# A change to a kernel

A Trainium2 kernel in Tile for eight cores. Each change is traced through the code before it is run; then its result is given, and at the end why.

## The reference

~~~python
import jax, jax.numpy as jnp
from jax import lax
import numpy as np
D_MODEL = 1024
BATCH = 1
SEQ = 1024
DEPTH = 1
N_META = 16
GLA_HEADS = 4
GLA_DK = D_MODEL // 2
GLA_DV = D_MODEL
GLA_DKH = GLA_DK // GLA_HEADS
GLA_DVH = GLA_DV // GLA_HEADS
GLA_RANK = 16
GATE_TAU = 16.0
CHUNK = 64
META_PAD = CHUNK - N_META
CONF_CH = D_MODEL
CONF_K = 31
D_FF = 2816
FFN_K = 3
IN_WIDTHS = (GLA_DK, GLA_DK, GLA_DV, GLA_DV, GLA_RANK, 2 * CONF_CH, D_MODEL, D_MODEL)
N_IN = sum(IN_WIDTHS)
RMS_EPS = 1e-6
LN_EPS = 1e-5
kernel_name = "gla_conformer_gated_hybrid_block"
def split_points(widths):
    pts, acc = [], 0
    for w in widths[:-1]:
        acc += w
        pts.append(acc)
    return pts
def rms_norm(x, g):
    xf = x.astype(jnp.float32)
    y = xf * lax.rsqrt(jnp.mean(xf * xf, axis=-1, keepdims=True) + RMS_EPS)
    return (y * g.astype(jnp.float32)).astype(x.dtype)
def layer_norm(x, g, b):
    xf = x.astype(jnp.float32)
    mu = jnp.mean(xf, axis=-1, keepdims=True)
    var = jnp.mean(jnp.square(xf - mu), axis=-1, keepdims=True)
    y = (xf - mu) * lax.rsqrt(var + LN_EPS)
    return (y * g.astype(jnp.float32) + b.astype(jnp.float32)).astype(x.dtype)
def causal_dwconv(x, w, b):
    K, C = w.shape
    out = lax.conv_general_dilated(
        x, w[:, None, :].astype(x.dtype), window_strides=(1,), padding=[(K - 1, 0)],
        dimension_numbers=("NWC", "WIO", "NWC"), feature_group_count=C)
    return out + b.astype(x.dtype)
def gla_chunked(q, k, v, log_a):
    out_dtype = v.dtype
    q, k, v, log_a = (t.astype(jnp.float32) for t in (q, k, v, log_a))
    B, H, T, dk = q.shape
    dv = v.shape[-1]
    n = T // CHUNK
    def to_chunks(t):
        return jnp.moveaxis(t.reshape(B, H, n, CHUNK, t.shape[-1]), 2, 0)
    qc, kc, vc, ac = (to_chunks(t) for t in (q, k, v, log_a))
    mask = jnp.tril(jnp.ones((CHUNK, CHUNK), dtype=bool))[:, :, None]
    def step(S, inp):
        qi, ki, vi, ai = inp
        b = jnp.cumsum(ai, axis=-2)
        b_last = b[..., -1:, :]
        o_inter = jnp.einsum('bhck,bhkv->bhcv', qi * jnp.exp(b), S)
        diff = b[..., :, None, :] - b[..., None, :, :]
        decay = jnp.where(mask, jnp.exp(jnp.where(mask, diff, 0.0)), 0.0)
        scores = jnp.einsum('bhik,bhjk,bhijk->bhij', qi, ki, decay)
        o = o_inter + jnp.einsum('bhij,bhjv->bhiv', scores, vi)
        S_new = S * jnp.exp(b_last)[..., 0, :, None] + jnp.einsum(
            'bhck,bhcv->bhkv', ki * jnp.exp(b_last - b), vi)
        return S_new, o
    S0 = jnp.zeros((B, H, dk, dv), jnp.float32)
    _, oc = lax.scan(step, S0, (qc, kc, vc, ac))
    return jnp.moveaxis(oc, 0, 2).reshape(B, H, T, dv).astype(out_dtype)
def setup_float32(seed: int = 0) -> dict:
    key = jax.random.key(0)
    ks = jax.random.split(key, 24)
    nrm = lambda k, shape, s: jax.random.normal(k, shape, jnp.float32) * s
    return {
        "x": nrm(ks[0], (BATCH, SEQ, D_MODEL), 1.0),
        "meta_tokens": nrm(ks[1], (N_META, D_MODEL), 1.0),
        "norm_mix_g": 1.0 + nrm(ks[2], (DEPTH, D_MODEL), 0.02),
        "w_in": nrm(ks[3], (DEPTH, D_MODEL, N_IN), D_MODEL ** -0.5),
        "w_alpha_up": nrm(ks[4], (DEPTH, GLA_RANK, GLA_DK), GLA_RANK ** -0.5),
        "b_alpha": nrm(ks[5], (DEPTH, GLA_DK), 0.1),
        "gla_norm_g": 1.0 + nrm(ks[6], (DEPTH, GLA_DV), 0.02),
        "w_gla_o": nrm(ks[7], (DEPTH, GLA_DV, D_MODEL), GLA_DV ** -0.5),
        "conf_dw_w": nrm(ks[8], (DEPTH, CONF_K, CONF_CH), CONF_K ** -0.5),
        "conf_dw_b": nrm(ks[9], (DEPTH, CONF_CH), 0.02),
        "conf_ln_g": 1.0 + nrm(ks[10], (DEPTH, CONF_CH), 0.02),
        "conf_ln_b": nrm(ks[11], (DEPTH, CONF_CH), 0.02),
        "w_conf_o": nrm(ks[12], (DEPTH, CONF_CH, D_MODEL), CONF_CH ** -0.5),
        "w_out": nrm(ks[13], (DEPTH, D_MODEL, D_MODEL), D_MODEL ** -0.5),
        "norm_ffn_g": 1.0 + nrm(ks[14], (DEPTH, D_MODEL), 0.02),
        "w_up": nrm(ks[15], (DEPTH, D_MODEL, 2 * D_FF), D_MODEL ** -0.5),
        "ffn_dw_w": nrm(ks[16], (DEPTH, FFN_K, D_FF), FFN_K ** -0.5),
        "ffn_dw_b": nrm(ks[17], (DEPTH, D_FF), 0.02),
        "w_down": nrm(ks[18], (DEPTH, D_FF, D_MODEL), D_FF ** -0.5),
        "final_norm_g": 1.0 + nrm(ks[19], (D_MODEL,), 0.02),
    }
def reference_float32(x, meta_tokens, norm_mix_g, w_in, w_alpha_up, b_alpha, gla_norm_g, w_gla_o,
              conf_dw_w, conf_dw_b, conf_ln_g, conf_ln_b, w_conf_o, w_out, norm_ffn_g,
              w_up, ffn_dw_w, ffn_dw_b, w_down, final_norm_g):
    B, S, D = x.shape
    L = S + N_META
    meta = jnp.broadcast_to(meta_tokens[None].astype(x.dtype), (B, N_META, D))
    h = jnp.concatenate([meta, x], axis=1)
    pts = split_points(IN_WIDTHS)
    seq_pad = [(0, 0), (0, 0), (META_PAD, 0), (0, 0)]
    def heads(t):
        return t.reshape(B, L, GLA_HEADS, -1).transpose(0, 2, 1, 3)
    for l in range(DEPTH):
        u = rms_norm(h, norm_mix_g[l])
        proj = u @ w_in[l]
        q, k, v, r, a_lr, c_in, g_gla, g_conf = jnp.split(proj, pts, axis=-1)
        log_a = jax.nn.log_sigmoid(
            (a_lr @ w_alpha_up[l] + b_alpha[l]).astype(jnp.float32)) / GATE_TAU
        qh = jnp.pad(heads(q) * (GLA_DKH ** -0.5), seq_pad)
        kh = jnp.pad(heads(k), seq_pad)
        vh = jnp.pad(heads(v), seq_pad)
        ah = jnp.pad(heads(log_a), seq_pad)
        o = gla_chunked(qh, kh, vh, ah)[:, :, META_PAD:]
        o = rms_norm(o.transpose(0, 2, 1, 3), gla_norm_g[l].reshape(GLA_HEADS, GLA_DVH))
        o = o.reshape(B, L, GLA_DV) * jax.nn.silu(r)
        br_gla = o @ w_gla_o[l]
        c1, c2 = jnp.split(c_in, 2, axis=-1)
        c = c1 * jax.nn.sigmoid(c2)
        c = causal_dwconv(c, conf_dw_w[l], conf_dw_b[l])
        c = layer_norm(c, conf_ln_g[l], conf_ln_b[l])
        br_conf = jax.nn.silu(c) @ w_conf_o[l]
        merged = jax.nn.sigmoid(g_gla) * br_gla + jax.nn.sigmoid(g_conf) * br_conf
        h = h + merged @ w_out[l]
        u = rms_norm(h, norm_ffn_g[l])
        a, bv = jnp.split(u @ w_up[l], 2, axis=-1)
        a = causal_dwconv(a, ffn_dw_w[l], ffn_dw_b[l])
        h = h + (jax.nn.silu(a) * bv) @ w_down[l]
    h = rms_norm(h, final_norm_g)
    return h[:, N_META:]
_drawn_inputs = setup_float32
def setup_float32(seed=0):
    import zlib
    import numpy as np
    out = dict(_drawn_inputs(seed))
    spreads = {}
    factors = {'norm_mix_g': 3.497,
     'b_alpha': 3.729,
     'gla_norm_g': 8.0,
     'conf_dw_b': 19.407,
     'conf_ln_g': 59.064,
     'conf_ln_b': 64.0,
     'norm_ffn_g': 12.124,
     'ffn_dw_b': 16.78,
     'final_norm_g': 8.046}
    for name, (base, spread) in spreads.items():
        noise = np.random.default_rng([zlib.crc32(name.encode()), seed]).standard_normal(out[name].shape)
        drawn = base * np.exp(spread * noise) if base else spread * noise
        out[name] = __import__('jax').numpy.asarray(drawn.astype(out[name].dtype))
    for name, factor in factors.items():
        out[name] = (out[name] * factor).astype(out[name].dtype)
    return out
def setup_inputs():
    return {k: jnp.asarray(v).astype(jnp.bfloat16) for k, v in setup_float32(0).items()}
def reference(**inputs):
    out = reference_float32(**{k: v.astype(jnp.float32) for k, v in inputs.items()})
    return jax.tree.map(lambda v: v.astype(jnp.bfloat16), out)
~~~

## The kernel

This version passes the check below.

~~~python
import contextlib
import concourse.bass as bass
from concourse import mybir
BF = mybir.dt.bfloat16
F32 = mybir.dt.float32
AF = mybir.ActivationFunctionType
OP = mybir.AluOpType
PSUM = bass.MemoryType.PSUM
def input_shard_spec():
    return {
        "w_alpha_up": (None, None, ("core_a", "core_b")),
        "b_alpha": (None, ("core_a", "core_b")),
        "conf_dw_w": (None, None, ("core_a", "core_b", "hbm")),
        "conf_dw_b": (None, ("core_a", "core_b", "hbm")),
    }
def kernel(tc, ins, outs):
    nc = tc.nc
    out = outs[0]
    groups = [list(range(8))]
    x = ins["x"][0]
    w_in = ins["w_in"][0]
    KT = 8
    L = 1040
    NT = 130
    HT = 65
    pid = nc.sync.partition_id()
    hd = nc.sync.snap(pid >> 1)
    def after(a, b, sync=False, why="order"):
        kind = mybir.DependencyClass.Sync if sync else mybir.DependencyClass.NoSync
        tc.add_manual_dep(a.ins, b.ins.name, mybir.DependencyInfo(kind, mybir.DependencyReason.DATA), reason=why)
    with contextlib.ExitStack() as es:
        const = es.enter_context(tc.tile_pool(name="const", bufs=1))
        work = es.enter_context(tc.tile_pool(name="work", bufs=2))
        wpool = es.enter_context(tc.tile_pool(name="wp", bufs=7))
        pmm = es.enter_context(tc.tile_pool(name="pmm", bufs=4, space=PSUM))
        ptp = es.enter_context(tc.tile_pool(name="ptp", bufs=2, space=PSUM))
        pacc = es.enter_context(tc.tile_pool(name="pacc", bufs=2, space=PSUM))
        dram = es.enter_context(tc.tile_pool(name="dram", bufs=1, space=bass.MemoryType.DRAM))
        def ps_mm(shape, name="mm"):
            return pmm.tile(shape, F32, tag="mm", name=name)
        xo = const.tile([128, 1024], BF, name="xo", tag="xo")
        nc.sync.dma_start(out=xo[:], in_=x[bass.ds(pid * 128, 128), :])
        meta_sb = const.tile([16, 1024], BF, name="meta_sb", tag="mx")
        vec0 = const.tile([8, 128], BF, name="vec0")
        wtp = const.tile([128, 8, KT, 128], BF, name="wtp", tag="wtp")
        wdma_tp = []
        held = []
        def tp_w(j, col):
            wdma_tp.append(nc.sync.dma_start(out=wtp[:, j], in_=w_in[:, bass.ds(col, 128)].rearrange("(k p) c -> p k c", p=128)))
            return wtp[:, j]
        nc.scalar.dma_start(out=vec0[:], in_=ins["norm_mix_g"][0].rearrange("(m p) -> m p", p=128))
        nc.scalar.dma_start(out=meta_sb[:], in_=ins["meta_tokens"][:, :])
        wa = const.tile([128, KT, 32], BF, name="wa")
        nc.vector.memset(wa[:], 0.0)
        nc.sync.dma_start(out=wa[:, :, 0:16], in_=w_in[:, 3072:3088].rearrange("(k p) c -> p k c", p=128))
        wk = tp_w(0, hd * 128 + 512)
        wq = tp_w(1, hd * 128)
        wup = const.tile([128, 128], BF, name="wup")
        nc.vector.memset(wup[:], 0.0)
        for g in range(4):
            nc.sync.dma_start(out=wup[32 * g:32 * g + 16, :], in_=ins["w_alpha_up"][0])
        vec2 = const.tile([2, 128], BF, name="vec2")
        nc.sync.dma_start(out=vec2[0:1, :], in_=ins["b_alpha"][:, :])
        nc.sync.dma_start(out=vec2[1:2, :], in_=ins["conf_dw_b"][:, :])
        wv = tp_w(2, pid * 128 + 1024)
        held.append(wdma_tp[-1])
        wc2 = tp_w(3, pid * 128 + 3088 + 1024)
        wc1 = tp_w(4, pid * 128 + 3088)
        cwj = const.tile([36, 4, 128], BF, name="cwj")
        nc.vector.memset(cwj[:], 0.0)
        for s in range(4):
            nc.sync.dma_start(out=cwj[5 - s:36 - s, s, :], in_=ins["conf_dw_w"][0])
        vecs = const.tile([128, 128], BF, name="vecs")
        nc.vector.memset(vecs[:], 0.0)
        r0 = 0
        for nm, rows in (("gla_norm_g", 8), ("conf_ln_g", 8), ("conf_ln_b", 8),
                         ("norm_ffn_g", 8), ("ffn_dw_w", 66), ("ffn_dw_b", 22)):
            src = ins[nm]
            if nm == "ffn_dw_w":
                src = src[0].rearrange("k (m p) -> (k m) p", p=128)
            else:
                src = src[0].rearrange("(m p) -> m p", p=128)
            nc.sync.dma_start(out=vecs[r0:r0 + rows, :], in_=src)
            r0 += rows
        hal = dram.tile([16, 1024], BF, name="hal")
        nc.sync.dma_start(out=hal[0:2, :], in_=ins["meta_tokens"][14:16, :])
        nc.sync.dma_start(out=hal[2:16, :].rearrange("(j t) d -> j t d", t=2),
                            in_=x[0:896, :].rearrange("(j q) d -> j q d", q=128)[:, 126:128, :])
        wr = tp_w(6, pid * 128 + 2048)
        wgc = tp_w(5, pid * 128 + 6160)
        wgg = tp_w(7, pid * 128 + 5136)
        ident = const.tile([128, 128], BF, name="ident")
        nc.gpsimd.memset(ident[:], 1.0)
        nc.gpsimd.affine_select(out=ident[:], in_=ident[:], compare_op=OP.is_equal, fill=0.0, base=0,
                                pattern=[[-1, 128]], channel_multiplier=1)
        mhalf = const.tile([128, 8], F32, name="mhalf")
        nc.gpsimd.memset(mhalf[:], -0.5)
        eps6 = const.tile([128, 1], F32, name="eps6")
        nc.gpsimd.memset(eps6[:], 1e-6)
        one1 = const.tile([128, 1], F32, name="one1")
        nc.gpsimd.memset(one1[:], 1.0)
        tri = const.tile([128, 128], BF, name="tri")
        nc.gpsimd.memset(tri[:], 1.0)
        nc.gpsimd.affine_select(out=tri[:], in_=tri[:], compare_op=OP.is_ge, fill=0.0, base=0,
                                pattern=[[1, 128]], channel_multiplier=-1)
        nc.gpsimd.memset(tri[0:64, 64:128], 0.0)
        resm = const.tile([128, L], BF, name="resm")
        nc.vector.memset(resm[:], 1.0)
        nc.vector.memset(resm[:, 0:1], 0.0)
        nc.vector.memset(resm[:, 16::64], 0.0)
        ones = const.tile([128, 128], BF, name="ones")
        nc.vector.memset(ones[:], 1.0)
        pre6 = nc.scalar.preload_act_table_set("natural_log_exp_and_others")
        wz = const.tile([128, 512], BF, name="wz", tag="aS")
        nc.vector.memset(wz[:], 0.0)
        wzp = ps_mm([128, 512], name="wzp")
        for i in range(9):
            nc.tensor.matmul(wzp[:], lhsT=wz[:, 0:128], rhs=wz[:], start=True, stop=True)
        pv0 = ptp.tile([128, 8], BF, tag="tp", name="pv0")
        nc.tensor.transpose(pv0[:], vec0[:], ident[0:8, 0:8])
        gmix = const.tile([128, 8], F32, name="gmix")
        nc.vector.tensor_copy(gmix[:], pv0[:])
        usend = [const.tile([128, 512], BF, name=f"us{h}") for h in range(2)]
        uX = [const.tile([128, 8, 512], BF, name=f"uX{h}", tag=f"uX{h}") for h in range(2)]
        uM = const.tile([128, KT, 16], BF, name="uM")
        def xtile(src, n, dst):
            ss = work.tile([128, 1], F32, name="ss", bufs=3)
            junk = work.tile([128, 1024], BF, name="junk", bufs=1)
            after(nc.scalar.activation(junk[0:n, :], src, AF.Square, accum_out=ss[0:n, :]), pre6)
            rs = work.tile([128, 1], F32, name="rs", bufs=3)
            after(nc.scalar.activation(rs[0:n, :], ss[0:n, :], AF.Ln, scale=1.0 / 1024, bias=eps6[0:n, :]), pre6)
            after(nc.scalar.activation(rs[0:n, :], rs[0:n, :], AF.Exp, scale=-0.5), pre6)
            xd = work.tile([128, 128], BF, name="xd", bufs=3)
            nc.vector.tensor_scalar(out=xd[0:n, 0:n], in0=ident[0:n, 0:n], scalar1=rs[0:n, :], scalar2=None, op0=OP.mult)
            for h in range(2):
                pt = (ptp, pacc)[h].tile([128, 4, 128], F32, tag=("tp", "acc")[h], name="pt")
                for k in range(4):
                    nc.tensor.matmul(pt[:, k, 0:n], lhsT=src[:, 512 * h + 128 * k:512 * h + 128 * k + 128], rhs=xd[0:n, 0:n],
                                     start=True, stop=True)
                if h == 0 or n == 16:
                    last = nc.vector.tensor_tensor(out=dst[h], in0=pt[:, :, 0:n],
                                                   in1=gmix[:, 4 * h:4 * h + 4].unsqueeze(2).to_broadcast([128, 4, n]), op=OP.mult)
                else:
                    for k in range(4):
                        last = nc.scalar.mul(dst[h][:, k, :], pt[:, k, 0:n], gmix[:, 4 + k:5 + k])
            return last
        def gather(dst, src, name):
            with tc.collective(replica_groups=groups, shared_outs=[dst[:]], sems=1, stream=name) as cc:
                (rsem,) = cc.sems
                inc = cc.remote_dma_broadcast_einops(dst[:], src[:], remote_sem=rsem, repeat="R p f -> S p R f")
                cc.wait_inc(rsem, inc, acquire=[dst[:]])
        def ux(k, r0, r1):
            return uX[k // 4][:, r0:r1, 128 * (k % 4):128 * (k % 4) + 128]
        PIECES = [(0, 400), (400, 384), (784, 256)]
        CH = [(0, 7), (7, 13), (13, 17)]
        kS = const.tile([128, L], BF, name="kS")
        qS = const.tile([128, L], BF, name="qS")
        aS = const.tile([128, L], BF, name="aS", tag="aS")
        gS = const.tile([128, L], F32, name="gS")
        bS = const.tile([128, L], F32, name="bS")
        Eq = const.tile([128, L], BF, name="Eq")
        Ek = const.tile([128, L], BF, name="Ek")
        bm = const.tile([128, 17], F32, name="bm")
        bl = const.tile([128, 17], F32, name="bl")
        T16 = 1.0 / 16.0
        BLK = [(0, 3), (3, 6), (6, 8)]
        def proj(w, pi, m0=0, p=None, hs=(0, 1)):
            if p is None:
                p = ps_mm([128, 512])
            o = 16 - m0 if pi == 0 else 0
            r0, r1 = BLK[pi]
            if pi == 0 and 0 in hs:
                for k in range(KT):
                    nc.tensor.matmul(p[:, 0:o], lhsT=w[:, k, :], rhs=uM[:, k, m0:16], start=(k == 0), stop=(k == KT - 1))
            for h in hs:
                for k in range(4 * h, 4 * h + 4):
                    nc.tensor.matmul(p[:, o:o + 128 * (r1 - r0)], lhsT=w[:, k, :], rhs=ux(k, r0, r1), start=(k == 0), stop=(k == KT - 1))
            return p
        exps = []
        def alpha(pi):
            c0, n = PIECES[pi]
            p = pacc.tile([128, 512], F32, tag="acc", name="pal")
            r0, r1 = BLK[pi]
            o = 16 if pi == 0 else 0
            for lo in ((0, 1) if pi == 0 else (1,)):
                for r in range(2):
                    for g in range(4):
                        k = 4 * r + g
                        nc.tensor.matmul(p[32 * g:32 * g + 32, o:n] if lo else p[32 * g:32 * g + 32, 0:16], lhsT=wa[:, k, :],
                                         rhs=ux(k, r0, r1) if lo else uM[:, k, :], start=(r == 0), stop=(r == 1))
            nc.scalar.copy(aS[:, c0:c0 + n], p[:, 0:n])
        def decay(pi):
            c0, n = PIECES[pi]
            pz = ptp.tile([128, 512], F32, tag="tp", name="pz")
            nc.tensor.matmul(pz[:, 0:n], lhsT=wup[:], rhs=aS[:, c0:c0 + n], start=True, stop=True)
            nc.vector.tensor_scalar(out=gS[:, c0:c0 + n], in0=pz[:, 0:n], scalar1=balpha, scalar2=0.0, op0=OP.add, op1=OP.min)
            ab = work.tile([128, 400], F32, name="ab")
            nc.scalar.activation(ab[:, 0:n], pz[:, 0:n], AF.Abs, bias=balpha)
            after(nc.scalar.activation(ab[:, 0:n], ab[:, 0:n], AF.Exp, scale=-1.0), pre6)
            nc.scalar.activation(ab[:, 0:n], ab[:, 0:n], AF.Ln, bias=one1[:])
            nc.vector.tensor_sub(gS[:, c0:c0 + n], gS[:, c0:c0 + n], ab[:, 0:n])
            nc.vector.tensor_tensor_scan(out=bS[:, c0:c0 + n], data0=resm[:, c0:c0 + n], data1=gS[:, c0:c0 + n], initial=0.0,
                                         op0=OP.mult, op1=OP.add)
            ca, cb = CH[pi]
            e0 = c0
            if pi == 0:
                nc.gpsimd.tensor_copy(bm[:, 0:1], bS[:, 7:8])
                nc.gpsimd.tensor_copy(bl[:, 0:1], bS[:, 15:16])
                ca, e0 = 1, 16
            nch = cb - ca
            nc.gpsimd.tensor_copy(bm[:, ca:cb], bS[:, e0 + 31:e0 + 64 * nch:64])
            nc.gpsimd.tensor_copy(bl[:, ca:cb], bS[:, e0 + 63:e0 + 64 * nch:64])
            eS = gS
            if pi == 0:
                nc.vector.tensor_scalar(out=eS[:, 0:16], in0=bS[:, 0:16], scalar1=bS[:, 7:8], scalar2=None, op0=OP.subtract)
            nc.vector.tensor_tensor(out=eS[:, e0:c0 + n].rearrange("p (c t) -> p c t", t=64),
                                    in0=bS[:, e0:c0 + n].rearrange("p (c t) -> p c t", t=64),
                                    in1=bS[:, e0 + 31:e0 + 64 * nch:64].unsqueeze(2).to_broadcast([128, nch, 64]), op=OP.subtract)
            nc.vector.tensor_scalar(out=eS[:, c0:c0 + n], in0=eS[:, c0:c0 + n], scalar1=640.0, scalar2=-640.0, op0=OP.min, op1=OP.max)
            exps.append(nc.scalar.activation(Eq[:, c0:c0 + n], eS[:, c0:c0 + n], AF.Exp, scale=T16))
            exps.append(nc.scalar.activation(Ek[:, c0:c0 + n], eS[:, c0:c0 + n], AF.Exp, scale=-T16))
        def keys(pi, p=None, hs=(0, 1)):
            c0, n = PIECES[pi]
            p = proj(wk, pi, p=p, hs=hs)
            if 1 in hs:
                nc.scalar.copy(kS[:, c0:c0 + n], p[:, 0:n])
            return p
        def queries(pi, p=None, hs=(0, 1)):
            c0, n = PIECES[pi]
            p = proj(wq, pi, p=p, hs=hs)
            if 1 in hs:
                nc.scalar.mul(qS[:, c0:c0 + n], p[:, 0:n], 128 ** -0.5)
            return p
        def weigh(t_, e_, pi):
            c0, n = PIECES[pi]
            nc.vector.tensor_mul(t_[:, c0:c0 + n], t_[:, c0:c0 + n], e_[:, c0:c0 + n])
        v_sb = const.tile([128, 9, 128], BF, name="v_sb")
        def values(a, b):
            p = ps_mm([128, 4, 128])
            for i in range(a, b):
                n = 16 if i == 0 else 128
                for k in range(KT):
                    nc.tensor.matmul(p[0:n, i - a, :], lhsT=uM[:, k, :] if i == 0 else ux(k, i - 1, i)[:, 0, :], rhs=wv[:, k, :],
                                     start=(k == 0), stop=(k == KT - 1))
            nn = 16 if a == 0 else 128
            nc.scalar.copy(v_sb[0:nn, a:b, :], p[0:nn, 0:b - a, :])
        hT = const.tile([128, KT, NT], BF, name="hT")
        sched = es.enter_context(contextlib.ExitStack())
        sched.enter_context(tc.manual_schedule(engines={mybir.EngineType.PE}))
        ulast = xtile(xo[:], 128, [u[:].rearrange("p (k t) -> p k t", k=4) for u in usend])
        for d in held:
            after(d, ulast, sync=True, why="the exchange goes first")
        gather(uX[0], usend[0], "u0")
        gather(uX[1], usend[1], "u1")
        xtile(meta_sb[:], 16, [uM[:, 4 * h:4 * h + 4, :] for h in range(2)])
        pt = ptp.tile([128, 8, 128], BF, tag="tp", name="pt")
        for k in range(KT):
            nc.tensor.transpose(pt[:, k, :], xo[:, 128 * k:128 * k + 128], ident[:])
        nc.vector.tensor_copy(hT[:, :, 2:NT], pt[:])
        for i in range(6):
            nc.tensor.matmul(wzp[:], lhsT=wz[:, 0:128], rhs=wz[:], start=True, stop=True)
        pv2 = ptp.tile([128, 2], BF, tag="tp", name="pv2")
        nc.tensor.transpose(pv2[:], vec2[:], ident[0:2, 0:2])
        v2T = const.tile([128, 2], F32, name="v2T")
        nc.vector.tensor_copy(v2T[:], pv2[:])
        balpha = v2T[:, 0:1]
        cbias = v2T[:, 1:2]
        pk0 = keys(0, None, (0,))
        pk1 = keys(1, None, (0,))
        pq0 = queries(0, None, (0,))
        alpha(0)
        alpha(1)
        keys(0, pk0, (1,))
        decay(0)
        weigh(kS, Ek, 0)
        keys(1, pk1, (1,))
        decay(1)
        weigh(kS, Ek, 1)
        queries(0, pq0, (1,))
        weigh(qS, Eq, 0)
        alpha(2)
        queries(1)
        weigh(qS, Eq, 1)
        decay(2)
        keys(2)
        weigh(kS, Ek, 2)
        queries(2)
        weigh(qS, Eq, 2)
        values(0, 1)
        values(1, 5)
        values(5, 9)
        fs = const.tile([128, 17], F32, name="fs")
        nc.gpsimd.tensor_sub(fs[:], bl[:], bm[:])
        nc.gpsimd.tensor_add(fs[:, 0:16], fs[:, 0:16], bm[:, 1:17])
        exps.append(nc.scalar.activation(fs[:, 0:16], fs[:, 0:16], AF.Exp, scale=T16))
        pre18 = nc.scalar.preload_act_table_set("silu_and_others")
        for e in exps:
            after(pre18, e)
        def act18(*a, **kw):
            i = nc.scalar.activation(*a, **kw)
            after(i, pre18)
            return i
        m32 = const.tile([128, 32], BF, name="m32")
        nc.vector.tensor_add(m32[:], ident[:, 0:32], ident[:, 32:64])
        nc.vector.tensor_add(m32[:], m32[:], ident[:, 64:96])
        nc.vector.tensor_add(m32[:], m32[:], ident[:, 96:128])
        nc.vector.tensor_scalar(out=m32[:], in0=m32[:], scalar1=0.5, scalar2=None, op0=OP.mult)
        cwg = const.tile([36, 4, 4, 32], BF, name="cwg")
        nc.gpsimd.tensor_copy(cwg[:], cwj[:].rearrange("q s (g c) -> q g s c", g=4))
        pw = ptp.tile([128, 4, 36], BF, tag="tp", name="pw")
        for g in range(4):
            nc.tensor.transpose(pw[:, g, :], cwg[:, g, :, :].rearrange("q s c -> q (s c)"), ident[0:36, 0:36])
        wsc = const.tile([128, 4, 36], BF, name="wsc")
        nc.vector.tensor_copy(wsc[:], pw[:])
        Wd = const.tile([128, 4, 36, 32], BF, name="Wd", tag="Wd")
        for g in range(4):
            nc.gpsimd.tensor_tensor(out=Wd[:, g], in0=wsc[:, g, :].unsqueeze(2).to_broadcast([128, 36, 32]),
                                    in1=m32[:].unsqueeze(1).to_broadcast([128, 36, 32]), op=OP.mult)
        def cols(i):
            return (0, 16) if i == 0 else (16 + 128 * (i - 1), 128)
        kT = const.tile([128, 9, 128], BF, name="kT")
        scT = const.tile([128, 9, 128], BF, name="scT")
        def scores(a, b):
            nn = 16 if a == 0 else 128
            p = ptp.tile([128, 4, 128], BF, tag="tp", name="kTp")
            for i in range(a, b):
                c0, n = cols(i)
                nc.tensor.transpose(p[0:n, i - a, :], kS[:, c0:c0 + n], ident[:])
            nc.vector.tensor_copy(kT[0:nn, a:b, :], p[0:nn, 0:b - a, :])
            p = ps_mm([128, 4, 128])
            for i in range(a, b):
                c0, n = cols(i)
                nc.tensor.matmul(p[0:n, i - a, 0:n], lhsT=kS[:, c0:c0 + n], rhs=qS[:, c0:c0 + n], start=True, stop=True)
            nc.vector.tensor_tensor(out=scT[0:nn, a:b, 0:nn], in0=p[0:nn, 0:b - a, 0:nn],
                                    in1=tri[0:nn, 0:nn].unsqueeze(1).to_broadcast([nn, b - a, nn]), op=OP.mult)
        th = const.tile([128, 4, 260], BF, name="th", tag="th")
        Y = const.tile([128, 4, 268], BF, name="Y")
        nc.vector.memset(Y[:, :, 0:8], 0.0)
        def proj4(w, g):
            p = ps_mm([128, 512])
            for k in range(KT):
                for s in range(4):
                    nc.tensor.matmul(p[32 * s:32 * s + 32, 0:4], lhsT=w[:, k, 32 * g:32 * g + 32], rhs=uM[:, k, s:16:4],
                                     start=(k == 0), stop=(k == KT - 1))
            for k in range(KT):
                for s in range(4):
                    nc.tensor.matmul(p[32 * s:32 * s + 32, 4:260], lhsT=w[:, k, 32 * g:32 * g + 32], rhs=ux(k, 0, 8)[:, :, s:128:4],
                                     start=(k == 0), stop=(k == KT - 1))
            return p
        def gated(g):
            p2 = proj4(wc2, g)
            act18(th[:, g, :], p2[:, 0:260], AF.Tanh, scale=0.5)
            p1 = proj4(wc1, g)
            nc.vector.scalar_tensor_tensor(out=Y[:, g, 8:268], in0=th[:, g, :], scalar=1.0, in1=p1[:, 0:260], op0=OP.add, op1=OP.mult)
        Sp = const.tile([128, 17, 128], BF, name="Sp")
        Wst = [None]
        def state0():
            p0 = ps_mm([128, 128], name="kv0")
            nc.tensor.matmul(p0[:], lhsT=kT[0:16, 0, :], rhs=v_sb[0:16, 0, :], start=True, stop=True)
            Wst[0] = work.tile([128, 128], F32, name="W", bufs=3)
            nc.vector.tensor_copy(Wst[0][:], p0[:])
        def states(grp):
            kv = []
            for half in (0, 1):
                p = pacc.tile([128, 4, 128], F32, tag="acc", name="kv")
                for j in range(4):
                    i = 1 + 4 * grp + j
                    if 2 * i - 1 + half < 16:
                        nc.tensor.matmul(p[:, j, :], lhsT=kT[64 * half:64 * half + 64, i, :],
                                         rhs=v_sb[64 * half:64 * half + 64, i, :], start=True, stop=True)
                kv.append(p)
            for j in range(4):
                for half in (0, 1):
                    W = Wst[0]
                    c = 2 * (1 + 4 * grp + j) - 1 + half
                    nc.scalar.activation(Sp[:, c, :], W[:], AF.Copy, scale=fs[:, c - 1:c])
                    if c < 16:
                        W2 = work.tile([128, 128], F32, name="W", bufs=3)
                        nc.vector.scalar_tensor_tensor(out=W2[:], in0=W[:], scalar=fs[:, c - 1:c], in1=kv[half][:, j, :],
                                                       op0=OP.mult, op1=OP.add)
                        Wst[0] = W2
        gated(0)
        gated(1)
        scores(0, 1)
        scores(1, 4)
        scores(4, 7)
        gated(2)
        scores(7, 9)
        state0()
        states(0)
        gated(3)
        states(1)
        pv = ptp.tile([128, 128], BF, tag="tp", name="pv")
        nc.tensor.transpose(pv[:], vecs[:], ident[:])
        vT = const.tile([128, 128], F32, name="vT")
        nc.vector.tensor_copy(vT[:], pv[:])
        ggla = vT[:, 0:8]
        lng = vT[:, 8:16]
        lnb = vT[:, 16:24]
        gffn = vT[:, 24:32]
        fw = vT[:, 32:98].rearrange("p (k m) -> p k m", k=3)
        fb = vT[:, 98:120]
        snd = [const.tile([128, 8, w * NT], BF, name=f"snd{i}") for i, w in enumerate((1, 2, 2))]
        rcv = [const.tile([128, 8, w * NT], BF, name=f"rcv{i}") for i, w in enumerate((1, 2, 2))]
        def a2a(rcv, snd, name):
            with tc.collective(replica_groups=groups, shared_outs=[rcv[:]], sems=1, stream=name) as cc:
                (rsem,) = cc.sems
                inc = cc.remote_dma_broadcast_einops(rcv[:], snd[:], remote_sem=rsem, rearrange="R p S f -> S p R f")
                cc.wait_inc(rsem, inc, acquire=[rcv[:]])
        def gate_proj(w, dst, o, func, scale, pieces=(0, 1, 2)):
            for pi in pieces:
                n = (386, 384, 256)[pi]
                p = proj(w, pi, 14)
                a, b = ((0, 3), (3, 6), (6, 8))[pi]
                lo = 0
                if pi == 0:
                    act18(dst[:, 0, o:o + 2], p[:, 0:2], func, scale=scale)
                    lo = 2
                act18(dst[:, a:b, o + 2:o + NT], p[:, lo:n].rearrange("p (s t) -> p s t", t=128), func, scale=scale)
            if 2 in pieces:
                nc.vector.tensor_copy(dst[:, 1:8, o:o + 2], dst[:, 0:7, o + 128:o + 130])
        for rhos in ((0, 1), (2,), (3,)):
            p = ps_mm([128, 512])
            lo = 4 if rhos[0] < 2 else 3
            for i, rho in enumerate(rhos):
                for d in range(9):
                    for g in range(4):
                        nc.tensor.matmul(p[32 * g:32 * g + 32, 256 * i:256 * i + 260 - lo], lhsT=Wd[:, g, 4 * d + 3 - rho, :],
                                         rhs=Y[:, g, lo + d:260 + d], start=(d == 0), stop=(d == 8))
            for i, rho in enumerate(rhos):
                o = 256 * i
                if lo == 3:
                    nc.scalar.activation(snd[0][:, 0, rho - 2:rho - 1], p[:, 0:1], AF.Identity, bias=cbias)
                    o = 1
                nc.scalar.activation(snd[0][:, :, 2 + rho:NT:4], p[:, o:o + 256].rearrange("p (s t) -> p s t", t=32),
                                     AF.Identity, bias=cbias)
        nc.vector.tensor_copy(snd[0][:, 1:8, 0:2], snd[0][:, 0:7, 128:130])
        a2a(rcv[0], snd[0], "x0")
        gate_proj(wr, snd[1], NT, AF.Silu, 1.0)
        for (a, b) in ((0, 1), (1, 5), (5, 9)):
            p = ps_mm([128, 4, 128])
            for i in range(a, b):
                c0, n = cols(i)
                nc.tensor.matmul(p[:, i - a, 0:n], lhsT=v_sb[0:n, i, :], rhs=scT[0:n, i, 0:n], start=(i == a), stop=(i == 0),
                                 skip_group_check=True)
                if i > 0:
                    for half in (0, 1):
                        c = 1 + 2 * (i - 1) + half
                        nc.tensor.matmul(p[:, i - a, 64 * half:64 * half + 64], lhsT=Sp[:, c, :],
                                         rhs=qS[:, c0 + 64 * half:c0 + 64 * half + 64], start=False, stop=(i == b - 1 and half == 1),
                                         skip_group_check=True)
            if a == 0:
                nc.vector.tensor_copy(snd[1][:, 0, 0:2], p[:, 0, 14:16])
            else:
                nc.vector.tensor_copy(snd[1][:, a - 1:b - 1, 2:NT], p[:])
        nc.vector.tensor_copy(snd[1][:, 1:8, 0:2], snd[1][:, 0:7, 128:130])
        a2a(rcv[1], snd[1], "x1")
        def rstd_sum(sq, groups_of_k, dim, eps):
            G = len(groups_of_k)
            p = ptp.tile([HT, 2, G], F32, tag="tp", name="psum_sq")
            for h, ks in enumerate(groups_of_k):
                for j in range(2):
                    for n_, k in enumerate(ks):
                        nc.tensor.matmul(p[:, j, h:h + 1], lhsT=sq[:, k, HT * j:HT * j + HT], rhs=ones[:, 0:1],
                                         start=(n_ == 0), stop=(n_ == len(ks) - 1))
            st = work.tile([HT, 2, G], F32, name="st")
            nc.vector.tensor_scalar(out=st[:], in0=p[:], scalar1=1.0 / dim, scalar2=eps, op0=OP.mult, op1=OP.add)
            nc.gpsimd.tensor_tensor(out=st[:], in0=st[:], in1=mhalf[0:HT, 0:2 * G].rearrange("p (j h) -> p j h", j=2), op=OP.pow)
            dg = work.tile([HT, G, 2, HT], BF, name="dg")
            for h in range(G):
                nc.vector.tensor_tensor(out=dg[:, h], in0=ident[0:HT, 0:HT].unsqueeze(1).to_broadcast([HT, 2, HT]),
                                        in1=st[:, :, h:h + 1].to_broadcast([HT, 2, HT]), op=OP.mult)
            return dg
        def rstd_bcast(dg, G, dst):
            for h0 in range(0, G, 2):
                w_ = min(2, G - h0)
                pb = ptp.tile([128, 512], F32, tag="tp", name="pbc")
                for i in range(w_):
                    nc.tensor.matmul(pb[:, NT * i:NT * i + NT], lhsT=ones[0:HT, :], rhs=dg[:, h0 + i].rearrange("p j t -> p (j t)"),
                                     start=True, stop=True)
                nc.vector.tensor_copy(dst[:, h0:h0 + w_, :], pb[:, 0:w_ * NT].rearrange("p (h t) -> p h t", h=w_))
        gate_proj(wgc, snd[2], 0, AF.Tanh, 0.5, (0,))
        crv = rcv[0][:]
        p = ps_mm([128, NT])
        for k in range(KT):
            nc.tensor.matmul(p[:], lhsT=ones[:], rhs=crv[:, k, :], start=(k == 0), stop=(k == KT - 1))
        mu = work.tile([128, NT], F32, name="mu")
        nc.vector.tensor_scalar(out=mu[:], in0=p[:], scalar1=1.0 / 1024, scalar2=None, op0=OP.mult)
        cc_ = const.tile([128, KT, NT], BF, name="cc_", tag="Ek")
        nc.vector.tensor_tensor(out=cc_[:], in0=crv, in1=mu[:].unsqueeze(1).to_broadcast([128, KT, NT]), op=OP.subtract)
        sq2 = work.tile([128, KT, NT], BF, name="sq")
        nc.vector.tensor_mul(sq2[:], cc_[:], cc_[:])
        rln = work.tile([128, 1, NT], BF, name="rln")
        gate_proj(wgc, snd[2], 0, AF.Tanh, 0.5, (1, 2))
        dln = rstd_sum(sq2, [range(8)], 1024.0, 1e-5)
        gate_proj(wgg, snd[2], NT, AF.Tanh, 0.5, (0,))
        rstd_bcast(dln, 1, rln)
        sc_ = const.tile([128, KT, NT], BF, name="sc_", tag="th")
        for q4 in range(2):
            s4 = slice(4 * q4, 4 * q4 + 4)
            nc.vector.tensor_tensor(out=cc_[:, s4, :], in0=cc_[:, s4, :], in1=rln[:].to_broadcast([128, 4, NT]), op=OP.mult)
            for k in range(4 * q4, 4 * q4 + 4):
                act18(sc_[:, k, :], cc_[:, k, :], AF.Silu, scale=lng[:, k:k + 1], bias=lnb[:, k:k + 1])
        gate_proj(wgg, snd[2], NT, AF.Tanh, 0.5, (1,))
        rrv = rcv[1][:, :, NT:2 * NT]
        rg = const.tile([128, KT, NT], BF, name="rg", tag="Eq")
        nc.vector.tensor_tensor(out=rg[:], in0=rrv, in1=ggla.unsqueeze(2).to_broadcast([128, KT, NT]), op=OP.mult)
        orv = rcv[1][:, :, 0:NT]
        sq = work.tile([128, KT, NT], BF, name="sq")
        nc.vector.tensor_mul(sq[:], orv, orv)
        z = const.tile([128, KT, NT], BF, name="z", tag="kS")
        nc.vector.tensor_mul(z[:], orv, rg[:])
        dgl = rstd_sum(sq, [(2 * h, 2 * h + 1) for h in range(4)], 256.0, 1e-6)
        gate_proj(wgg, snd[2], NT, AF.Tanh, 0.5, (2,))
        a2a(rcv[2], snd[2], "x2")
        wdma = []
        def wload(dst, src, kt, n):
            i = nc.sync.dma_start(out=dst.rearrange("p (k c) -> p k c", k=kt), in_=src.rearrange("(k p) c -> p k c", p=128))
            if len(wdma) >= 2:
                after(i, wdma[-2], sync=True, why="pace")
            wdma.append(i)
        def mat1024(src, name, tile=None):
            parts = []
            for h in range(2):
                t = tile[:, 4096 * h:4096 * h + 4096] if tile is not None else wpool.tile([128, 4096], BF, tag="w", name=f"{name}{h}")[:]
                wload(t, src[:, 512 * h:512 * h + 512], 8, 512)
                parts.append(t.rearrange("p (k c) -> p k c", k=8))
            return lambda m, k: parts[m // 4][:, k, 128 * (m % 4):128 * (m % 4) + 128]
        xh = const.tile([2, 1024], BF, name="xh", tag="mx")
        nc.sync.dma_start(out=xh[:], in_=hal[bass.ds(pid * 2, 2), :])
        gfin = const.tile([128, 1024], BF, name="gfin", tag="xo")
        nc.sync.dma_start(out=gfin[:], in_=ins["final_norm_g"].rearrange("(o d) -> o d", o=1).to_broadcast([128, 1024]))
        wco = mat1024(ins["w_conf_o"][0], "wco")
        wo_t = const.tile([128, 8192], BF, name="wo_t", tag="big")
        wo = mat1024(ins["w_gla_o"][0], "wo", wo_t)
        wout = mat1024(ins["w_out"][0], "wout")
        wu = ins["w_up"][0]
        wups = []
        pair = None
        for j in range(11):
            if j in (3, 4):
                t = const.tile([128, 4096], BF, name=f"wu{j}", tag=f"uX{j - 3}")[:]
            elif j in (5, 6):
                if j == 5:
                    pair = const.tile([128, 8192], BF, name=f"wu{j}", tag="wtp")
                t = pair[:, 4096 * ((j - 1) % 2):4096 * ((j - 1) % 2) + 4096]
            else:
                t = wpool.tile([128, 4096], BF, tag="w", name=f"wu{j}")[:]
            wload(t[:, 0:2048], wu[:, 256 * j:256 * j + 256], 8, 256)
            wload(t[:, 2048:4096], wu[:, 2816 + 256 * j:2816 + 256 * j + 256], 8, 256)
            wups.append(t.rearrange("p (h k c) -> p h k c", h=2, k=8))
        wd = ins["w_down"][0]
        wds = []
        for j in range(6):
            kts = 4 if j < 5 else 2
            t = wpool.tile([128, 4096], BF, tag="w", name=f"wd{j}")[:]
            wload(t[:, 0:1024 * kts], wd[512 * j:512 * j + 128 * kts, :], kts, 1024)
            wds.append(t.rearrange("p (k c) -> p k c", k=4))
        pt2 = ptp.tile([128, 8, 2], BF, tag="tp", name="pt2")
        for k in range(KT):
            nc.tensor.transpose(pt2[:, k, :], xh[:, 128 * k:128 * k + 128], ident[0:2, 0:2])
        nc.vector.tensor_copy(hT[:, :, 0:2], pt2[:])
        MG = ((0, 3), (3, 6), (6, 8))
        def big(w, rhs, evac, mg_=MG):
            for (a, b) in mg_:
                p = ps_mm([128, 3, NT])
                for m in range(a, b):
                    for k in range(KT):
                        nc.tensor.matmul(p[:, m - a, :], lhsT=w(m, k), rhs=rhs[:, k, :], start=(k == 0), stop=(k == KT - 1))
                evac(a, b, p[:, 0:b - a, :])
        tcf = rcv[2][:, :, 0:NT]
        tg = rcv[2][:, :, NT:2 * NT]
        mg = const.tile([128, KT, NT], BF, name="mg", tag="aS")
        def ev_conf(a, b, p):
            nc.vector.scalar_tensor_tensor(out=mg[:, a:b, :], in0=tcf[:, a:b, :], scalar=1.0, in1=p, op0=OP.add, op1=OP.mult)
        big(wco, sc_, ev_conf, MG[:1])
        rog = const.tile([128, 4, NT], BF, name="rog")
        rstd_bcast(dgl, 4, rog)
        nc.vector.tensor_tensor(out=z[:].rearrange("p (h s) t -> p h s t", s=2), in0=z[:].rearrange("p (h s) t -> p h s t", s=2),
                                in1=rog[:].unsqueeze(2).to_broadcast([128, 4, 2, NT]), op=OP.mult)
        big(wco, sc_, ev_conf, MG[1:])
        def ev_gla(a, b, p):
            t = work.tile([128, 3, NT], BF, name="cft")
            nc.vector.scalar_tensor_tensor(out=t[:, 0:b - a, :], in0=tg[:, a:b, :], scalar=1.0, in1=p, op0=OP.add, op1=OP.mult)
            nc.vector.tensor_add(mg[:, a:b, :], mg[:, a:b, :], t[:, 0:b - a, :])
        big(wo, z, ev_gla)
        h1 = const.tile([128, KT, NT], BF, name="h1", tag="qS")
        sq3 = work.tile([128, KT, NT], BF, name="sq")
        hg = const.tile([128, KT, NT], BF, name="hg", tag="Eq")
        def ev_out(a, b, p):
            nc.vector.scalar_tensor_tensor(out=h1[:, a:b, :], in0=p, scalar=0.5, in1=hT[:, a:b, :], op0=OP.mult, op1=OP.add)
            nc.vector.tensor_tensor(out=hg[:, a:b, :], in0=h1[:, a:b, :], in1=gffn[:, a:b].unsqueeze(2).to_broadcast([128, b - a, NT]),
                                    op=OP.mult)
            nc.scalar.activation(sq3[:, a:b, :], h1[:, a:b, :], AF.Square)
        big(wout, mg, ev_out)
        NPRE = 3
        rff = work.tile([128, 1, NT], BF, name="rln")
        u2 = const.tile([128, KT, NT], BF, name="u2", tag="resm")
        def up(m, rhs):
            w = wups[m // 2]
            mm = m % 2
            p = ps_mm([128, 2, NT])
            for h in range(2):
                for k in range(KT):
                    nc.tensor.matmul(p[:, h, :], lhsT=w[:, h, k, 128 * mm:128 * mm + 128], rhs=rhs[:, k, :],
                                     start=(k == 0), stop=(k == KT - 1))
            return p
        pre = [up(0, hg)]
        dff = rstd_sum(sq3, [range(8)], 1024.0, 1e-6)
        pre.append(up(1, hg))
        pre.append(up(2, hg))
        rstd_bcast(dff, 1, rff)
        nc.vector.tensor_tensor(out=u2[:], in0=hg[:], in1=rff[:].to_broadcast([128, KT, NT]), op=OP.mult)
        act = const.tile([128, 22, 128], BF, name="act", tag="Wd")
        for m in range(22):
            if m < NPRE:
                p = work.tile([128, 2, NT], F32, name="pn")
                nc.vector.tensor_tensor(out=p[:], in0=pre[m][:], in1=rff[:].to_broadcast([128, 2, NT]), op=OP.mult)
            else:
                p = up(m, u2)
            t = work.tile([128, 128], F32, name="fft", bufs=3)
            nc.scalar.activation(t[:], p[:, 0, 2:130], AF.Identity, scale=fw[:, 2, m:m + 1], bias=fb[:, m:m + 1])
            nc.vector.scalar_tensor_tensor(out=t[:], in0=p[:, 0, 1:129], scalar=fw[:, 1, m:m + 1], in1=t[:], op0=OP.mult, op1=OP.add)
            nc.vector.scalar_tensor_tensor(out=t[:], in0=p[:, 0, 0:128], scalar=fw[:, 0, m:m + 1], in1=t[:], op0=OP.mult, op1=OP.add)
            sl = work.tile([128, 128], BF, name="ffs", bufs=3)
            act18(sl[:], t[:], AF.Silu)
            nc.vector.tensor_mul(act[:, m, :], sl[:], p[:, 1, 2:130])
        sel = const.tile([128, 64], BF, name="sel")
        nc.gpsimd.tensor_add(sel[:], ident[:, 0:64], ident[:, 64:128])
        fin = const.tile([128, 1024], BF, name="fin", tag="kT")
        every = const.tile([128, 8, 1024], BF, name="every", tag="big")
        oview = out[0].rearrange("(r t p) d -> t p r d", t=2, p=64)
        FSL = [slice(0, 64), slice(64, 128)]
        def down(half):
            pool, tag = ((pacc, "acc"), (pmm, "mm"))[half]
            po = [pool.tile([128, 512], F32, tag=tag, name=f"po{h}") for h in range(2)]
            for i in range(11):
                for h in range(2):
                    for par in range(2):
                        m = 2 * i + par
                        w = wds[m // 4]
                        nc.tensor.matmul(po[h][FSL[par], :], lhsT=act[:, m, 64 * half:64 * half + 64],
                                         rhs=w[:, m % 4, 512 * h:512 * h + 512], start=(i == 0), stop=(i == 10),
                                         skip_group_check=True)
            return po
        def merge(half, po):
            s = FSL[half]
            ps = []
            for h in range(2):
                pb = work.tile([128, 512], BF, name="pb", bufs=2)
                (nc.scalar.copy if h == 0 else nc.vector.tensor_copy)(pb[:], po[h][:])
                p = ptp.tile([128, 512], F32, tag="tp", name="pf")
                for k in range(4):
                    nc.tensor.matmul(p[s, 128 * k:128 * k + 128], lhsT=h1[:, 4 * h + k, 2 + 64 * half:66 + 64 * half], rhs=ident[:],
                                     start=(k == 0), stop=False, skip_group_check=True)
                nc.tensor.matmul(p[s, :], lhsT=sel[:], rhs=pb[:], start=False, stop=True, skip_group_check=True)
                ps.append(p)
            return ps
        def finish(half, ps):
            s = FSL[half]
            sf = work.tile([128, 2], F32, name="sf")
            junk = work.tile([128, 1024], BF, name="junk", bufs=1)
            nc.scalar.activation(junk[s, 0:512], ps[0][s, :], AF.Square, accum_out=sf[s, 0:1])
            nc.scalar.activation(junk[s, 512:1024], ps[1][s, :], AF.Square, accum_out=sf[s, 1:2])
            sf1 = work.tile([128, 1], F32, name="sf1")
            nc.vector.tensor_add(sf1[s, :], sf[s, 0:1], sf[s, 1:2])
            nc.vector.tensor_scalar(out=sf1[s, :], in0=sf1[s, :], scalar1=1.0 / 1024, scalar2=1e-6, op0=OP.mult, op1=OP.add)
            rf = work.tile([128, 1], F32, name="rf")
            nc.gpsimd.tensor_tensor(out=rf[s, :], in0=sf1[s, :], in1=mhalf[s, 0:1], op=OP.pow)
            for h in range(2):
                nc.vector.scalar_tensor_tensor(out=fin[s, 512 * h:512 * h + 512], in0=ps[h][s, :], scalar=rf[s, :],
                                               in1=gfin[s, 512 * h:512 * h + 512], op0=OP.mult, op1=OP.mult)
            with tc.collective(replica_groups=groups, shared_outs=[every[s]], sems=1, stream=f"out{half}") as cc:
                (rsem,) = cc.sems
                inc = cc.remote_dma_broadcast_einops(every[s], fin[s, :], remote_sem=rsem, repeat="R p f -> S p R f")
                cc.wait_inc(rsem, inc, acquire=[every[s]])
            nc.sync.dma_start(out=oview[half], in_=every[s])
        poA = down(0)
        psA = merge(0, poA)
        poB = down(1)
        finish(0, psA)
        finish(1, merge(1, poB))
~~~

## The check

Each version is built for the chip and then run in the instruction-level simulator with its race detector on. The run must end, and the outputs must be finite and agree with the reference within bounds. A version can fail by a data race, a semaphore race, a deadlock, NaN or inf, wrong values, a read of memory that it has not written, or a refusal by the build. The simulator fills memory that was never written with NaN and refuses most reads of bytes that still belong to an earlier tile. Tile gives a tile its slot at its first write; tiles of one tag take their slots in the order in which the code first writes them, while other ready work may be reordered; a deadlock over slots is found when the kernel is built.

## Change 1, to the kernel above

~~~diff
--- before.py
+++ after.py
@@ -157,7 +157,7 @@
         qS = const.tile([128, L], BF, name="qS")
         aS = const.tile([128, L], BF, name="aS", tag="aS")
         gS = const.tile([128, L], F32, name="gS")
-        bS = const.tile([128, L], F32, name="bS")
+        bS = const.tile([128, L], F32, name="bS", tag="bS")
         Eq = const.tile([128, L], BF, name="Eq")
         Ek = const.tile([128, L], BF, name="Ek")
         bm = const.tile([128, 17], F32, name="bm")
@@ -281,8 +281,8 @@
         alpha(2)
         queries(1)
         weigh(qS, Eq, 1)
+        keys(2)
         decay(2)
-        keys(2)
         weigh(kS, Ek, 2)
         queries(2)
         weigh(qS, Eq, 2)
@@ -333,25 +333,20 @@
                 nc.tensor.matmul(p[0:n, i - a, 0:n], lhsT=kS[:, c0:c0 + n], rhs=qS[:, c0:c0 + n], start=True, stop=True)
             nc.vector.tensor_tensor(out=scT[0:nn, a:b, 0:nn], in0=p[0:nn, 0:b - a, 0:nn],
                                     in1=tri[0:nn, 0:nn].unsqueeze(1).to_broadcast([nn, b - a, nn]), op=OP.mult)
-        th = const.tile([128, 4, 260], BF, name="th", tag="th")
+        G = const.tile([128, L], BF, name="G", tag="th")
         Y = const.tile([128, 4, 268], BF, name="Y")
         nc.vector.memset(Y[:, :, 0:8], 0.0)
-        def proj4(w, g):
-            p = ps_mm([128, 512])
-            for k in range(KT):
+        def gated(pi):
+            c0, n = PIECES[pi]
+            th = work.tile([128, 400], BF, name="thp")
+            p2 = proj(wc2, pi)
+            act18(th[:, 0:n], p2[:, 0:n], AF.Tanh, scale=0.5)
+            p1 = proj(wc1, pi)
+            nc.vector.scalar_tensor_tensor(out=G[:, c0:c0 + n], in0=th[:, 0:n], scalar=1.0, in1=p1[:, 0:n], op0=OP.add, op1=OP.mult)
+        def phases(c0, c1):
+            for g in range(4):
                 for s in range(4):
-                    nc.tensor.matmul(p[32 * s:32 * s + 32, 0:4], lhsT=w[:, k, 32 * g:32 * g + 32], rhs=uM[:, k, s:16:4],
-                                     start=(k == 0), stop=(k == KT - 1))
-            for k in range(KT):
-                for s in range(4):
-                    nc.tensor.matmul(p[32 * s:32 * s + 32, 4:260], lhsT=w[:, k, 32 * g:32 * g + 32], rhs=ux(k, 0, 8)[:, :, s:128:4],
-                                     start=(k == 0), stop=(k == KT - 1))
-            return p
-        def gated(g):
-            p2 = proj4(wc2, g)
-            act18(th[:, g, :], p2[:, 0:260], AF.Tanh, scale=0.5)
-            p1 = proj4(wc1, g)
-            nc.vector.scalar_tensor_tensor(out=Y[:, g, 8:268], in0=th[:, g, :], scalar=1.0, in1=p1[:, 0:260], op0=OP.add, op1=OP.mult)
+                    nc.vector.tensor_copy(Y[32 * s:32 * s + 32, g, 8 + c0 // 4:8 + c1 // 4], G[32 * g:32 * g + 32, c0 + s:c1:4])
         Sp = const.tile([128, 17, 128], BF, name="Sp")
         Wst = [None]
         def state0():
@@ -380,15 +375,16 @@
                                                        op0=OP.mult, op1=OP.add)
                         Wst[0] = W2
         gated(0)
-        gated(1)
         scores(0, 1)
         scores(1, 4)
+        gated(1)
+        phases(0, 784)
         scores(4, 7)
         gated(2)
-        scores(7, 9)
+        phases(784, 1040)
         state0()
         states(0)
-        gated(3)
+        scores(7, 9)
         states(1)
         pv = ptp.tile([128, 128], BF, tag="tp", name="pv")
         nc.tensor.transpose(pv[:], vecs[:], ident[:])
@@ -564,9 +560,11 @@
         def big(w, rhs, evac, mg_=MG):
             for (a, b) in mg_:
                 p = ps_mm([128, 3, NT])
-                for m in range(a, b):
-                    for k in range(KT):
-                        nc.tensor.matmul(p[:, m - a, :], lhsT=w(m, k), rhs=rhs[:, k, :], start=(k == 0), stop=(k == KT - 1))
+                for ks in ((range(6), range(6, KT)) if a == 0 else (range(KT),)):
+                    for m in range(a, b):
+                        for k in ks:
+                            nc.tensor.matmul(p[:, m - a, :], lhsT=w(m, k), rhs=rhs[:, k, :], start=(m == a and k == 0), stop=(k == KT - 1),
+                                             skip_group_check=True)
                 evac(a, b, p[:, 0:b - a, :])
         tcf = rcv[2][:, :, 0:NT]
         tg = rcv[2][:, :, NT:2 * NT]
@@ -593,29 +591,35 @@
                                     op=OP.mult)
             nc.scalar.activation(sq3[:, a:b, :], h1[:, a:b, :], AF.Square)
         big(wout, mg, ev_out)
-        NPRE = 3
+        NPRE = 4
         rff = work.tile([128, 1, NT], BF, name="rln")
         u2 = const.tile([128, KT, NT], BF, name="u2", tag="resm")
         def up(m, rhs):
             w = wups[m // 2]
             mm = m % 2
             p = ps_mm([128, 2, NT])
-            for h in range(2):
-                for k in range(KT):
-                    nc.tensor.matmul(p[:, h, :], lhsT=w[:, h, k, 128 * mm:128 * mm + 128], rhs=rhs[:, k, :],
-                                     start=(k == 0), stop=(k == KT - 1))
+            for ks in ((range(6), range(6, KT)) if m == 0 else (range(KT),)):
+                for h in range(2):
+                    for k in ks:
+                        nc.tensor.matmul(p[:, h, :], lhsT=w[:, h, k, 128 * mm:128 * mm + 128], rhs=rhs[:, k, :],
+                                         start=(h == 0 and k == 0), stop=(k == KT - 1), skip_group_check=True)
             return p
-        pre = [up(0, hg)]
+        raw = const.tile([128, NPRE, 2, NT], BF, name="raw", tag="bS")
+        def up_pre(m):
+            p = up(m, hg)
+            nc.scalar.copy(raw[:, m], p[:])
+            return raw[:, m]
+        pre = [up_pre(0)]
         dff = rstd_sum(sq3, [range(8)], 1024.0, 1e-6)
-        pre.append(up(1, hg))
-        pre.append(up(2, hg))
+        for m in range(1, NPRE):
+            pre.append(up_pre(m))
         rstd_bcast(dff, 1, rff)
         nc.vector.tensor_tensor(out=u2[:], in0=hg[:], in1=rff[:].to_broadcast([128, KT, NT]), op=OP.mult)
         act = const.tile([128, 22, 128], BF, name="act", tag="Wd")
         for m in range(22):
             if m < NPRE:
-                p = work.tile([128, 2, NT], F32, name="pn")
-                nc.vector.tensor_tensor(out=p[:], in0=pre[m][:], in1=rff[:].to_broadcast([128, 2, NT]), op=OP.mult)
+                p = work.tile([128, 2, NT], BF, name="pn")
+                nc.vector.tensor_tensor(out=p[:], in0=pre[m], in1=rff[:].to_broadcast([128, 2, NT]), op=OP.mult)
             else:
                 p = up(m, u2)
             t = work.tile([128, 128], F32, name="fft", bufs=3)
~~~

### Trace

1. Hunks in order.
 - `bS` gets an explicit `tag="bS"`, [128,1040] F32.
 - `keys(2)` moves ahead of `decay(2)`; `mm`, `acc` and `tp` PSUM tags.
 - `th` becomes `G` [128,1040] BF on tag `th`. `proj4` goes; `gated(pi)` uses `proj` and a work tile `thp`; `phases` fills `Y` by 16 VectorE copies per call.
 - The calls of `gated`, `scores`, `state0`, `states` are reordered.
 - `big` splits k into 0..5 and 6..7 for a==0, with a single start per bank.
 - `NPRE` 3→4; `up` has one start per bank; `raw` [128,4,2,130] BF on tag `bS`, filled by `nc.scalar.copy`; `pn` becomes BF.

2. `keys(2)` before `decay(2)`. Does anything feed `keys(2)` late? It runs `proj(wk, 2)` from `uX` and writes `kS[:, 784:1040]`; `weigh(kS, Ek, 2)` still follows both calls. PSUM `mm` then holds pk0, pk1, pq0 (evacuated by their second calls), then queries(1) and keys(2), each released by a ScalarE evacuation needing no later matmul. `alpha(2)`'s `acc` tile is copied to `aS` independently of `keys(2)`. Closed by `nc.scalar.copy(kS[:, c0:c0 + n], p[:, 0:n])`.

3. `gated(pi)`. Pieces are (0,400), (400,384), (784,256). For pi=0, `proj` writes p[:,0:16] from `uM` and p[:,16:400] from blocks 0..2; pi=1 writes 384 columns; pi=2 writes 256. All fit a 512-word bank. For pi=0 the second group's start clears the bank's bits, but the first group is complete and its data stay. `th[:, 0:n]` of at most 400 columns is written by Tanh and read by the `scalar_tensor_tensor`, whose only PSUM input is `p1`. `G` gets columns 0:400, 400:784, 784:1040, hence all 1040.

4. `phases` indices. Old layout: partition 32s+c, plane g, slot 8+j holds channel 32g+c at time 4j+s. New, s=0,g=0: `Y[0:32,0,8:204]` from `G[0:32,0:784:4]`, 196 on each side. Middle, g=2,s=1: `Y[32:64,2,8:204]` from `G[64:96,1:784:4]`: times 1..781, 196. Last, g=3,s=3, second call: `Y[96:128,3,204:268]` from `G[96:128,787:1040:4]`: 787..1039, 64. Both calls cover slots 8..267; the memset covers 0..7. The convolution's last read ends at 260+8=268. Every byte has a writer, and the (1+tanh) factor remains paired with the 0.5 in `m32`.

5. Are the copies legal across quadrants? Input starts at partition 32g, output at 32s, 32 partitions each. The Trainium skill's VectorE page treats input and output start quadrants as separate state: a mismatch with earlier instructions merely makes an instruction held. Its hang clause needs an instruction A with two SBUF tensor inputs in different quadrants; `tensor_copy` has one input. The AP steps 4 only in the free dimension; dim 0 steps one row. The neighbouring two-input vector operations start both SBUF inputs on the same partition. No fault.

6. Could `phases(0, 784)` race with `gated(2)` writing `G`? The columns are disjoint, 0:784 against 784:1040, and Tile orders `G`'s writes before reads. `sc_`, next on tag `th`, is 8·130·2=2080 bytes, the size of `G`; it is written after every `G` reader through the slot release.

7. Reordering. `state0` needs `kT[0:16,0]` (scores(0,1)). `states(0)` reads i=1..4: scores(1,4) and scores(4,7) come first. `states(1)` reads i=5..8: 5,6 from scores(4,7), 7,8 from scores(7,9), now just before it. `scT` planes are all written before the output matmuls. With PE in written order, is there a slot cycle? Each `gated` takes two `mm` slots freed by Tanh and the product; `kv0` is freed by a copy; the two `acc` tiles of `states(0)` are freed by the W chain, which uses only `fs`, `kv0` and `kv`. `act18` waits on `pre18`, which waits on `exps`; all their matmuls precede `gated(0)`. The two `thp` slots are freed by VectorE. No release needs a later PE instruction.

8. `big` flags. p is [128,3,130] F32, 1560 bytes: one bank. For (0,3): m=0,k=0 has start=True and clears the whole bank over four quadrants. m=1,k=0 and m=2,k=0 have start=False onto clear bits, so they overwrite; k=1..5 add; the second pass k=6,7 adds for m=0,1,2. Does any other start land in between? The only start is (m==a and k==0). For (3,6), m=3,k=0 starts; for (6,8), m=6. Per the Trainium skill's PSUM page this is the allowed idiom: first_mm on the first matmul of the bank, disjoint columns for later groups. `evac` comes after every matmul. Order closes it.

9. `up`. m=0: h=0,k=0 starts, h=1,k=0 overwrites on clear bits, k=6,7 follow for both. m≥1: h=0 runs all eight k, then h=1 overwrites at k=0. 1040 bytes, one bank. Correct sums.

10. `raw` and `pn`. `NPRE` is set before `raw`. Does 2080 bytes fit tag `bS` of 4160? Yes. The readers of `bS` (GpSimd copies to `bm`,`bl`; VectorE subtracts) end in `decay`, all before `ev_out` through data, so the slot frees. `raw[:, m]` is written by ScalarE for m=0..3 before `pre[m]` is read; `pre[m]` is now an AP, and its use without `[:]` matches. m=3 reads `wups[1]`, loaded as m=2 was. Each `mm` bank is freed by the copy; earlier three were held, so pressure falls. `tensor_tensor` takes two SBUF inputs from partition 0. `raw` and `pn` add two bf16 roundings, about 2^-9 each, on 4 of 22 blocks whose product is rounded to bf16 in `act` anyway. Not a values fault.

11. Name shadowing: `rstd_sum` assigns a local `G`, and `rstd_bcast` has a parameter `G`; neither touches the kernel's `G` used by `gated` and `phases`. No later kernel-level assignment to `G`.

12. Space, bytes per partition padded to 32. Const:
 - xo, mx 4096; wtp 16384; uX 16384; big 16384.
 - snd, rcv 20800; Wd 9216; gS, bS 8320; Sp 4352.
 - kS, qS, Eq, Ek, aS, resm, hT, th 16640.
 - v_sb, kT, scT 6912; Y 2144; us 2048; cwj, cwg 2048; rog 1056.
 - wa, vT 1024; vec0, wup, vec2, vecs, ident, tri, ones, uM 2048; wsc, bm, bl, fs 576.
 - m32, sel, gmix, v2T, mhalf, eps6, one1: 352.
 The sum is 130784. `wp` is 7·8192=57344. Work before: ss, rs 192, junk 2048, xd 768, ab 3200, W 1536, st 64, dg 2112, mu 1088, sq 4160, rln 576, cft 1600, pn 2112, fft 1536, ffs 768, pb 2048, sf/sf1/rf 192: 24000. Total before 212128. The change adds thp 2·800=1600 and shrinks pn from 2112 to 1088, giving 212704. 208 KiB is 212992, so 288 bytes remain. The page's figure is approximate and hidden constants are unseen, so this is the thin spot; the printed sum fits.

13. Weighing. Indices, flags, slots and dependencies all close. The riskiest new accesses are the quadrant-shifting copies, closed by `Y[32 * s:32 * s + 32, g, 8 + c0 // 4:8 + c1 // 4]` matching counts with one input. The remaining doubt is the 288-byte margin, where a build refusal would come first. The forecast is that the version passes.

Verdict before the run: it passes the check (chance of passing: 86 in 100).

### Result

The version passed the check.

## Why change 1 passed

A near version gave wrong values:

~~~text
AssertionError: relative error 7.951464e-01 > 2e-2
assert 0.7951463727945607 < 0.02
~~~

From that version to this one:

~~~diff
--- before.py
+++ after.py
@@ -564,5 +564,5 @@
                     for m in range(a, b):
                         for k in ks:
-                            nc.tensor.matmul(p[:, m - a, :], lhsT=w(m, k), rhs=rhs[:, k, :], start=(k == 0), stop=(k == KT - 1),
+                            nc.tensor.matmul(p[:, m - a, :], lhsT=w(m, k), rhs=rhs[:, k, :], start=(m == a and k == 0), stop=(k == KT - 1),
                                              skip_group_check=True)
                 evac(a, b, p[:, 0:b - a, :])
@@ -603,5 +603,5 @@
                     for k in ks:
                         nc.tensor.matmul(p[:, h, :], lhsT=w[:, h, k, 128 * mm:128 * mm + 128], rhs=rhs[:, k, :],
-                                         start=(k == 0), stop=(k == KT - 1), skip_group_check=True)
+                                         start=(h == 0 and k == 0), stop=(k == KT - 1), skip_group_check=True)
             return p
         raw = const.tile([128, NPRE, 2, NT], BF, name="raw", tag="bS")
~~~

The easiest place to break was the accumulation flag in `big` and `up`. With `ks` split into `range(6)` and `range(6, KT)`, all groups in one bank stay open at once: three m for a == 0, two h for m == 0.

The rule is from the Trainium skill's PSUM page: a matmul with `first_mm` clears the `has_written` bits of its whole 2 KiB bank in the quadrants it writes, and a matmul without it overwrites where the bit is clear.

The near version had `start=(k == 0)`. In `big`, k = 0 of m = 1 and of m = 2 cleared the bits of m = 0, and m = 2 those of m = 1. At k = 6 those two overwrote their sums, so k = 0..5 vanished; only m = 2 stayed whole. In `up(0, ...)`, h = 0 lost the same terms. The result was finite but wrong: relative error 7.951464e-01, with no other report.

This version has `start=(m == a and k == 0)` and `start=(h == 0 and k == 0)`: one clear per bank, before anything accumulates. Other groups first overwrite clear bits in disjoint columns, then add.

The earlier passing kernel also used `start=(k == 0)`, but there each group ran all eight k before the next start. Each flag's share of the error was not run separately.

On a chip. No chip run of this version is shown, and a pass in the simulator leaves that open.

The trace in hindsight. The forecast was right. Steps 8 and 9 decided it: one start per bank, later groups overwriting clear bits in disjoint columns. The near run confirms that this is where the change could fail. Step 13 instead named the quadrant-shifting copies of `phases` as riskiest; steps 4 and 5 close those, and the near version's diff leaves them alone.



The sums of step 12 recount to 130784 + 57344 + 24576 = 212704 bytes, 288 under 212992. That step rested on an approximate limit and on unseen constants; the pass settles that the build found space, not the exact margin. The pass also settles that the two added bf16 roundings of step 10 stay within the bounds.

To carry over. When a contraction loop is split so that several column groups of one PSUM bank are open together, check that only the first matmul issued in that bank and its quadrants carries start, and that the groups use disjoint columns.
